# A change to a kernel

A Trainium2 kernel in raw Bass. Each change is traced through the code before it is run; then its result is given, and at the end why.

## The inputs

From the reference program:

~~~python
D_MODEL = 1024
BATCH = 1
SEQ = 256
DEPTH = 2
MLA_HEADS = 8
MLA_NOPE_DIM = 64
MLA_ROPE_DIM = 32
MLA_V_DIM = 64
MLA_Q_RANK = 384
MLA_KV_RANK = 256
MLA_QK_DIM = MLA_NOPE_DIM + MLA_ROPE_DIM
MOBA_HEADS = 8
MOBA_HEAD_DIM = 64
MOBA_WIDTH = MOBA_HEADS * MOBA_HEAD_DIM
MOBA_BLOCK = 256
MOBA_TOPK = 3
MOBA_Q_CHUNK = 16
CONV_CH = 512
CONV_WIDTH = 31
D_FF = 2816
FFN_CONV_WIDTH = 3
ATTN_Q_BLOCK = 128
ROPE_THETA = 10000.0
NORM_EPS = 1e-6
N_BRANCH = 3
D_IN = MLA_Q_RANK + MLA_KV_RANK + MLA_ROPE_DIM + 3 * MOBA_WIDTH + 2 * CONV_CH + N_BRANCH * D_MODEL
GRID_W = 64
CTX_LEN = 256
D_FF_2 = 2752
N_MOD = 9
EPS = 1e-6
D_FOURIER = D_MODEL // 2
FOURIER_CH = 128
FOURIER_GROUPS = D_FOURIER // FOURIER_CH
D_SGU = D_MODEL // 2
SGU_CH = 128
SGU_GROUPS = D_SGU // SGU_CH
CHUNK = 128
HEAD_DIM = 128
N_HEADS = D_MODEL // HEAD_DIM
N_KV_HEADS = 2
GROUP = N_HEADS // N_KV_HEADS
ROPE_AXIS_DIM = HEAD_DIM // 2
Q_BLOCK = 128
_drawn_inputs = setup_inputs
def setup_inputs(seed=0):
    out = dict(first_inputs(seed))
    for name, value in second_inputs(seed + 1).items():
        if name != "x":
            out[name + "_2"] = value
    return out
def setup_inputs(seed=0):
    import zlib
    import numpy as np
    out = dict(_drawn_inputs(seed))
    spreads = {}
    factors = {'b_mod': 2.763,
     'mix_norm_g': 6.493,
     'mla_q_norm_g': 8.0,
     'mla_kv_norm_g': 8.0,
     'mla_qn_nope_g': 8.0,
     'mla_qn_rope_g': 8.0,
     'mla_kn_nope_g': 8.0,
     'mla_kn_rope_g': 8.0,
     'moba_qn_g': 8.0,
     'moba_kn_g': 8.0,
     'conv_dw_b': 8.0,
     'conv_ln_g': 8.0,
     'conv_ln_b': 8.0,
     'b_conv_pw2': 8.0,
     'ffn_norm_g': 2.932,
     'ffn_dw_b': 6.698,
     'ctx_2': 5.134,
     'b_mod_2': 3.467,
     'g_ffn1_2': 7.798,
     'g_mix_2': 6.854,
     'g_ffn2_2': 7.69,
     'g_v_2': 8.0,
     'b_s_2': 8.0,
     'g_q_2': 8.0,
     'g_k_2': 8.0}
    for name, (base, spread) in spreads.items():
        noise = np.random.default_rng([zlib.crc32(name.encode()), seed]).standard_normal(out[name].shape)
        drawn = base * np.exp(spread * noise) if base else spread * noise
        out[name] = __import__('jax').numpy.asarray(drawn.astype(out[name].dtype))
    for name, factor in factors.items():
        out[name] = (out[name] * factor).astype(out[name].dtype)
    return out
~~~

## The kernel

This version passes the check below. Parts that the changes do not touch are left out, as marked.

~~~python
from contextlib import ExitStack
import numpy as np
import concourse.bass as bass
from concourse import mybir
P = 128
D = 1024
KD = D // P
SUMMED = KD - 2
SEQ = 256
TOK = 2 * SEQ
DEPTH = 2
D_FF, D_FF_2 = 2816, 2752
FJ = D_FF // P
HALF = D_FF_2 % P
Q_RANK, KV_RANK, ROPE_A, NOPE = 384, 256, 32, 64
HEADS = 8
CONV_CH, TAPS, FFN_TAPS = 512, 31, 3
CC = CONV_CH // P
NMOD = (6, 9)
# ... lines 20 to 29 left out
ROWS_BANK, COLS_BANK = 6, 7
# ... lines 31 to 36 left out
TWO_PI = (6.28125, 0.0019350051879882812, 3.019916050561733e-07)
MASKED = -1e30
MIXER_MODS = ([("mod1_0", g) for g in (2, 3, 4)], [("mod1_1", g) for g in (2, 3, 4)])
def mixer_guests(l, stage, c):
    _, second, third = MIXER_MODS[l]
    if stage in ("uq", "uk"):
        return second, [2 * (stage == "uk"), 2 * (stage == "uk") + 1]
    first = {"qkb": 4, "conv": 0, "gate": 4}[stage] + c - 1
# ... lines 45 to 53 left out
OWN_MODS = {
# ... lines 55 to 72 left out
GUEST_PAIRS = (3,)
# ... lines 74 to 78 left out
    at = [i for i, own_slot in enumerate(OWN_SLOTS.get(up, [])) if own_slot == slot]
# ... lines 80 to 82 left out
        before, q = CARRIED[up]
        return OWN_MODS[before][q]
    return OWN_MODS[up][OWN_SUMS[up][j]] if j in OWN_SUMS.get(up, {}) else None
def guest_at(up, j):
    groups = FFN_MODS[up]
    if up in ("up_0", "up_1"):
        q, at = divmod(j, SPREAD + 1)
# ... lines 90 to 92 left out
    for q, group in enumerate(groups):
        first = GUEST_PAIRS[q] if up in OWN_MODS else 3 + q * (FJ // len(groups))
        if first <= j < first + 3:
            return group, list(range(KD))[(j - first) * (KD // 2):(j - first + 1) * (KD // 2)]
    return None, []
def is_own(name):
# ... lines 99 to 104 stand in the diff
    return [(e, k) for k in ks for e in (0, 1)]
def late(ks, n=2):
    ks = list(ks)
    return [(e, k) for part_ in (ks[:-n], ks[-n:]) for e in (0, 1) for k in part_]
# ... lines 109 to 112 left out
def weight_blocks():
# ... lines 114 to 117 left out
    def put(name, k, n):
        if s and s[-1] is not None and is_split(s[-1][0]) != is_split(name):
            align(UB)
        s.append((name, k, n))
# ... lines 122 to 128 left out
    def quad(name, n):
        for k in range(KD):
            for e in range(4):
                put(name, k, n + e)
# ... lines 133 to 137 left out
    def mods(*groups):
        align(UB)
        for name, g in groups:
            for k in range(KD):
                for n in range(KD):
                    put(name, k, g * KD + n)
    def guests(l, stage, c=0):
        (name, g), ks = mixer_guests(l, stage, c)
# ... lines 146 to 153 left out
    def ffn(up, down, width):
        align(UB)
        for lo, hi in hidden_ranges(width):
            starts.append(len(s) // UB)
            for j in range(lo, hi):
# ... lines 159 to 165 left out
                guest, ks = guest_at(up, j)
                for k in ks:
                    for n in range(KD):
                        put(guest[0], k, guest[1] * KD + n)
                own_(own_units(up, ("pair", j)))
            first = len(s)
            pair(down, late(range(lo, hi)), 0)
            linear(down, range(lo, hi), range(2, KD))
            align(UB)
            rest = s[first:]
            del s[first:]
# ... lines 177 to 185 stand in the diff
        guests(l, "uq")
        linear(f"uk_{l}", KV_RANK // P, range(HEADS // 2))
        guests(l, "uk")
        wide(f"uv_{l}", KV_RANK // P, 4)
# ... lines 190 to 228 left out
    at, n = {}, 0
# ... lines 230 to 241 left out
        at[name] = (n, size)
# ... lines 243 to 259 left out
    at, n = {EARLY_MAT: (0, P)}, P
    for name, size in PICKS:
        at[name] = (n, size)
        n += size
    for name in CONST_MATS:
        at[name] = (n, P)
        n += P
    for name, size in TABLES:
        at[name] = (n, size)
# ... lines 269 to 272 left out
        self.known, self.found, self.n = known, {}, 0
        self.guessed = []
        self.unit = 0
    def mark(self, name=None):
        self.n += 1
        if name is not None:
            assert name not in self.found, name
            self.found[name] = (self.n, self.unit)
        return 1
    def unit_of(self, name):
        return self.known.get(name, (0, 0))[1]
    def at(self, name):
        if name not in self.known:
            self.guessed.append(name)
        return self.known.get(name, (1, 0))[0]
    def has(self, name):
        return name in self.known
def build(nc, stream, cols_d, consts_d, x_d, ctx_d, pos_d, out_d, known, bank_of):
    blocks, ffn_starts = weight_blocks()
    vcol, vcols = vector_columns()
    ccol, ccols = const_columns()
    T, A, V, G = (Steps(known.get(e, {})) for e in "TAVG")
    new_banks = {}
    ctx = ExitStack()
    with ctx:
        def sb(name, shape, dt=F32):
            return ctx.enter_context(nc.sbuf_tensor(name, shape, dt))
        def sem(name):
            return ctx.enter_context(nc.semaphore(name))
# ... lines 302 to 311 left out
        hr = sb("h_split", [P, 2, KD, TOK], F32R)
        area = placed("area", [P, FJ * TOK])
        hidr = alias("hid_split", [P, FJ * TOK], F32R, "area")
        cols = sb("cols", [P, vcols])
        consts = sb("consts", [P, ccols])
        mods_sb = sb("mods_sb", [P, 2, NMOD[1] * KD * 2])
        rows = sb("rows", [P, 512])
        amod = sb("amod", [P, 3, KD, 2])
        rs = sb("rs", [P, TOK])
        qt = sb("qt", [P, HEADS, SEQ])
        kt = sb("kt", [P, HEADS, SEQ])
        sq = sb("sq", [P, HEADS, SEQ])
        rt = sb("rt", [P, 2, TOK])
# ... lines 325 to 339 left out
        cos_a = sb("cos_a", [P, SEQ])
        sin_a = sb("sin_a", [P, SEQ])
        cos_b = sb("cos_b", [P, SEQ])
        sin_b = sb("sin_b", [P, SEQ])
        pos_i = sg2[:, 0, :].bitcast(I32)
        mats_at, tables_at = ccol[CONST_MATS[0]][0], ccol[TABLES[0][0]][0]
        later_at = vcol["g_final"][0]
        silu_c = cols[:, vcol["c"][0]:vcol["c"][0] + KD * 32].rearrange("p (k v) -> p k v", v=32)
# ... lines 348 to 350 left out
        def squared(width, k):
            return sq[:, k, :] if width == SEQ else pair_of(sq if k < 4 else kt, k % 4)
# ... lines 353 to 363 left out
        tmp = part(0, KD * TOK, k=KD, t=TOK)
# ... lines 365 to 370 left out
        lat = part(u_end + 3072, 6 * SEQ, c=6, t=SEQ)
# ... lines 372 to 385 left out
        ps = ctx.enter_context(nc.psum_tensor("ps", [P, 8, 512], F32))
        tensor_done = sem("tensor_done")
        scalar_done = sem("scalar_done")
        vector_done = sem("vector_done")
        pool_done = sem("pool_done")
        columns_landed = sem("columns_landed")
        positions_landed = sem("positions_landed")
# ... lines 393 to 396 left out
        x_landed = sem("x_landed")
# ... lines 398 to 400 left out
        def col(name, k=0, n=1):
            return cols[:, vcol[name][0] + k:vcol[name][0] + k + n]
        def mat(name):
            return consts[:, ccol[name][0]:ccol[name][0] + ccol[name][1]]
        def bank(g):
            return ps[:, bank_of.get(g, 0), :]
# ... lines 407 to 409 left out
        def as_f32(a):
            return a.bitcast(F32)
        units = len(blocks) // UB
        split_units = [u for u in range(units) if any(q is not None and is_split(q[0]) for q in blocks[u * UB:(u + 1) * UB])]
        split_index = {u: n for n, u in enumerate(split_units)}
# ... lines 415 to 417 left out
        def upcoming(state, unit, reach, ahead=HEADS_RING - 1):
            base = sum(u <= unit for u in split_units) - 1
            while state[0] < len(split_units):
                n, u = state[0], split_units[state[0]]
                if not (u <= unit or (n <= base + ahead and u <= unit + reach)):
                    break
                yield n
                state[0] += 1
        block = ctx.enter_context(nc.Block())
        @block.sync
        def _(sp):
            sp.dma_start(cols[:, 0:later_at], cols_d[:, 0:later_at]).then_inc(columns_landed, 16)
            for u in range(units):
                slot = u % RING
                if u >= RING and is_own(first_name(u - RING)):
                    sp.wait_ge(vector_done, V.at(("unit", u - RING)))
                elif u >= RING:
                    sp.wait_ge(tensor_done, T.at(("unit", u - RING)))
                if u == ffn_starts[1]:
                    sp.wait_ge(tensor_done, T.at(((("b1", 1), "at"), "o", 7)))
                    sp.dma_start(x[:, 1, :, :], ctx_d).then_inc(context_landed, 16)
                sp.dma_start(ring[:, slot, :], stream[u, :, :]).then_inc(weights_landed[slot], 16)
# ... lines 440 to 450 stand in the diff
                    sp.dma_start(consts[:, tables_at:], consts_d[:, tables_at:]).then_inc(tables_landed, 16)
            sp.wait_ge(vector_done, V.at("final"))
            sp.dma_start(out_d, tmp[:, :, 0:SEQ]).then_inc(output_stored, 16)
            sp.wait_ge(output_stored, 16)
        @block.tensor
        def _(pe):
# ... lines 457 to 459 left out
            def take_bank(g, b=None):
                if b is None:
                    b = nbank[0] % BANKS
                    nbank[0] += 1
                old = tenant.get(b)
                if old is not None:
                    wait_read(old)
                new_banks[g] = b
                tenant[b] = g[:-1] if g[-1] == "second" else g
                return ps[:, b, :]
            def take_two(g):
                if nbank[0] % 2:
                    nbank[0] += 1
                b = nbank[0] % BANKS
                take_bank((*g, "second"), b + 1)
                take_bank(g, b)
                nbank[0] += 2
                return ps[:, b, 0:SEQ], ps[:, b + 1, 0:SEQ]
# ... lines 478 to 482 left out
            def weights(name, k, n, width=1):
                while blocks[cur[0]] is None or is_own(blocks[cur[0]][0]):
                    cur[0] += 1
                b = cur[0]
                assert blocks[b] == (name, k, n), (blocks[b], name, k, n)
                u = b // UB
                slot, at = u % RING, b % UB
                split = is_split(name)
                if at == 0 and split:
                    pe.wait_ge(vector_done, V.at(("rest", split_index[u])))
                elif at == 0:
                    pe.wait_ge(weights_landed[slot], 16 * (u // RING + 1))
                cur[0] += width
                T.unit = max(T.unit, u)
                e = b + width
                last = e % UB == 0 or all(q is None for q in blocks[e:e + UB - e % UB])
                where = slice(at * P, (at + width) * P)
                w = (heads[:, split_index[u] % HEADS_RING, where], rests[:, slot, where]) if split else \
                    ring[:, slot, where]
                return w, ("unit", u) if last else None
            def product(out, lhsT, rhs, first, last, done=None, unit=None):
                if isinstance(lhsT, tuple) and len(rhs) == 3 and out.shape[1] > SEQ:
                    nc.tensor.matmul(out, lhsT[0], rhs[2], start=first, stop=False)
                    ins = nc.tensor.matmul(out[:, 0:SEQ], lhsT[1], rhs[0], start=False, stop=last)
                elif isinstance(lhsT, tuple):
                    nc.tensor.matmul(out, lhsT[0], rhs[0], start=first, stop=False)
                    nc.tensor.matmul(out, lhsT[0], rhs[1], start=False, stop=False)
                    ins = nc.tensor.matmul(out, lhsT[1], rhs[0], start=False, stop=last)
                else:
                    ins = nc.tensor.matmul(out, lhsT, rhs, start=first, stop=last)
                if unit is not None:
                    T.found[unit] = (T.n + 1, T.unit)
                if done is not None or unit is not None:
                    ins.then_inc(tensor_done, T.mark(done))
# ... lines 517 to 520 left out
            def linear(out, name, ks, n, act, done=None, ready=None):
                ks = range(ks) if isinstance(ks, int) else ks
                for k in ks:
                    if ready is not None:
                        ready(k)
                    w, unit = weights(name, k, n)
                    product(out, w, act(k), k == ks[0], k == ks[-1], done if k == ks[-1] else None, unit)
            def linear_pair(outs, name, order, n, act, dones, ready=None):
                for at, (e, k) in enumerate(order):
# ... lines 530 to 532 left out
                    w, unit = weights(name, k, n + e)
                    product(outs[e], w, act(k), at == mine[0], at == mine[-1],
                            dones[e] if at == mine[-1] else None, unit)
            def linear_quad(outs, name, n, act, dones, ready, behind=lambda k: None):
                for k in range(KD):
                    ready(k)
                    for e in range(4):
                        w, unit = weights(name, k, n + e)
                        product(outs[e], w, act(k), k == 0, k == KD - 1, dones[e] if k == KD - 1 else None, unit)
                    behind(k)
            def mean_square_half(p, v, at_tiles=(KD - 2, KD - 1), total=None):
# ... lines 544 to 551 left out
                for k in at_tiles:
                    pe.wait_ge(scalar_done, A.at((q, "sq", k)))
# ... lines 554 to 579 left out
            def h_of(k, t=slice(0, TOK)):
                return hr[:, 0, k, t], hr[:, 1, k, t]
# ... lines 582 to 587 left out
                def ready(k):
                    if k not in seen:
                        seen.add(k)
                        fn(k)
                return ready
            def mean_square(p, T_, k, first=SUMMED - 1):
# ... lines 594 to 601 left out
                else:
                    pe.wait_ge(scalar_done, A.at((p, "sq", k)))
# ... lines 604 to 608 left out
            def keep_warm(p, T_):
# ... lines 610 to 615 left out
                pe.wait_ge(scalar_done, A.at(("read", (p, "ms"))))
                spare(4 if T_ == TOK else 2)
                pe.wait_ge(vector_done, V.at((p, "hn", 0)))
                spare(1)
            def norm(p, T_, first=SUMMED - 1):
                for k in range(first, KD):
                    mean_square(p, T_, k, first)
                keep_warm(p, T_)
                return once(lambda k: pe.wait_ge(vector_done, V.at((p, "h", k))))
            def mod_rows(name, g, ks=range(KD)):
                if 0 in ks:
                    for q in last_mod:
                        pe.wait_ge(scalar_done, A.at(("read", (q, "rows"))))
                    last_mod[:] = [(name, g)]
                for k in ks:
                    for r in range(2):
                        w, unit = weights(name, k, g * KD + 4 * r, 4)
                        t = 32 * (2 * (k % 2) + r)
                        done = ((name, g), "rows") if k == KD - 1 and r == 1 else None
                        product(ps[t:t + 32, ROWS_BANK, :], silu_c[:, k, :], w, k < 2, k >= KD - 2, done, unit)
            def own_rows(name, g):
                for q in last_mod:
                    pe.wait_ge(scalar_done, A.at(("read", (q, "rows"))))
# ... lines 639 to 647 left out
            def mod_cols(name, g):
                n = 2 * NVEC[int(name[3]) - 1]
                for q in last_cols:
                    wait_read(q)
                last_cols[:] = [((name, g), "cols")]
                pe.wait_ge(scalar_done, A.at(("read", ((name, g), "rows"))))
                for q in range(4):
                    product(ps[:, COLS_BANK, q * n:(q + 1) * n], rows[:, q * P:(q + 1) * P], mat(f"pick{name[3]}"),
                            True, True, ((name, g), "cols") if q == 3 else None)
# ... lines 657 to 663 left out
            def ffn(p, up, down, T_, ready, then=None, order=(0, 1), total=None, beside=None):
                shared = T_ == SEQ
                kinds = ("up",) if shared else ("gate", "up")
                hx = lambda k: h_of(k, slice(0, T_))
                def first_pairs():
                    if shared:
                        outs = [o for j in range(2) for o in take_two((p, "up", j))]
# ... lines 671 to 674 left out
                def pair(j, outs):
                    if shared:
                        outs = (outs[0][:, 0:SEQ], outs[0][:, SEQ:TOK])
# ... lines 678 to 680 left out
                for lo, hi in hidden_ranges(T_):
                    for j in range(lo, hi):
# ... lines 683 to 688 left out
                        guest, ks = guest_at(up, j)
# ... lines 690 to 699 left out
                    outs = [take_bank((p, "down", lo, m)) for m in range(2)]
# ... lines 701 to 730 left out
            def rotate(p, c, rot, tile, raw=False):
# ... lines 732 to 734 left out
                else:
                    pe.wait_ge(vector_done, V.at((p, "hn", c)))
                product(out, mat(rot), pair_of(tile, c), True, True, (p, "rot", c))
            def attention(p, tasks, scores, values, ready, between=lambda t: None):
                ready()
                for t in range(tasks + 3):
# ... lines 741 to 751 left out
                    if t >= 3:
                        s = t - 3
                        pe.wait_ge(scalar_done, A.at((p, "ptc", s)))
# ... lines 755 to 775 stand in the diff
                mod_rows(*guests[0], range(3))
                out = take_bank((p, "latms"))
                for k in range(6):
                    pe.wait_ge(scalar_done, A.at((p, "latsq", k // 2)))
                    row = 0 if k < 3 else 1 if k < 5 else 2
                    rows_in = slice(0, P) if k < 5 else slice(64, 96)
                    product(out[0:32, 0:SEQ], mat("one_col")[rows_in, 31 - row:63 - row], sq[rows_in, k, :],
                            k == 0, k == 5, (p, "latms") if k == 5 else None)
                mod_rows(*guests[0], range(3, KD))
# ... lines 785 to 790 left out
                def guests_behind(stage, c=0):
                    group, ks = mixer_guests(l, stage, c)
# ... lines 793 to 811 left out
                outs = [take_bank((p, "va", b)) for b in range(2)]
                for k in range(2):
                    w, unit = weights(f"uv_{l}", k, 0, 4)
# ... lines 815 to 856 left out
                outs = [take_bank((p, "vb", b)) for b in range(2)]
                for k in range(KD):
                    w, unit = weights(f"vb_{l}", k, 0, 4)
# ... lines 860 to 1111 left out
        def _(act):
# ... lines 1113 to 1116 left out
            def after(S, name, ahead=True):
                if ahead:
                    for n in upcoming(state, S.unit_of(name), 5):
                        split(n)
                A.unit = max(A.unit, S.unit_of(name))
                return S.at(name)
# ... lines 1123 to 1129 left out
            def next_split():
                if state[0] < len(split_units):
                    split(state[0])
                    state[0] += 1
# ... lines 1134 to 1137 left out
                    act.wait_ge(tensor_done, T.at(("unit", split_units[n - HEADS_RING])))
                nc.scalar.activation(heads[:, n % HEADS_RING, :], ring[:, u % RING, :], ACT.Copy)\
                  .then_inc(scalar_done, A.mark(("heads", n)))
            def norm(p, T_, halves, updated, shift, rows_first=None):
                if rows_first is None:
                    nc.scalar.activation(warm[:, 0:1], col("eps"), ACT.Sqrt).then_inc(scalar_done, A.mark())
                for k in range(KD):
                    if updated is not None:
                        act.wait_ge(vector_done, after(V, updated(k)))
                    nc.scalar.activation(squared(T_, k).rearrange("p (v t) -> p v t", v=T_ // SEQ),
                                         x[:, 0:T_ // SEQ, k, :], ACT.Square)\
                      .then_inc(scalar_done, A.mark((p, "sq", k)))
                act.wait_ge(tensor_done, after(T, (p, "ms"), rows_first is None))
                nc.scalar.activation(rs[:, 0:T_], bank((p, "ms"))[:, 0:T_], ACT.Sqrt, bias=col("eps"), scale=1.0 / D)\
                  .then_inc(scalar_done, A.mark(("read", (p, "ms"))))
                if shift is None:
                    return
                if rows_first is not None:
                    mod_rows(*rows_first, False)
                for k in range(KD):
                    if rows_first is not None and k in FIRST_SPLITS:
                        next_split()
                    if rows_first is None and k == 2:
                        prepare(p)
                    act.wait_ge(vector_done, after(V, (p, "hn", k), rows_first is None))
                    for v in range(halves):
                        t = slice(v * SEQ, (v + 1) * SEQ)
                        nc.scalar.activation(hr[:, 0, k, t], tmp[:, k, t], ACT.Identity, bias=shift(k, v))\
                          .then_inc(scalar_done, A.mark((p, "hh", k) if v == halves - 1 else None))
# ... lines 1167 to 1174 left out
            def root_half(p, v):
                q = (*p, v)
                act.wait_ge(tensor_done, T.at((q, "ms")))
                nc.scalar.activation(rs[:, half(v)], bank((q, "ms"))[:, half(v)], ACT.Sqrt, bias=col("eps"), scale=1.0 / D)\
                  .then_inc(scalar_done, A.mark(("read", (q, "ms"))))
            def tiles_half(p, v, shift, behind=lambda k: None):
                q = (*p, v)
                for k in range(KD):
                    act.wait_ge(vector_done, V.at((q, "hn", k)))
                    nc.scalar.activation(hr[:, 0, k, half(v)], tile_half(k), ACT.Identity, bias=shift(k, v))\
                      .then_inc(scalar_done, A.mark((q, "hh", k)))
                    behind(k)
            def warm_root():
                nc.scalar.activation(warm[:, 0:1], col("eps"), ACT.Sqrt).then_inc(scalar_done, A.mark())
            def halved_norm(p, prev, what, shift):
                last = (prev, *what, KD - 1, 0)
                warm_root()
                for k in range(KD - 2):
                    act.wait_ge(vector_done, after(V, x_step(prev, *what, k)))
                    nc.scalar.activation(squared(TOK, k).rearrange("p (v t) -> p v t", v=2), x[:, :, k, :], ACT.Square)\
                      .then_inc(scalar_done, A.mark((p, "sq", k)))
# ... lines 1196 to 1228 left out
            def roots(p, pairs, scale=1.0, between=None):
                for c in pairs:
# ... lines 1231 to 1233 left out
                    if c - 2 in pairs:
                        act.wait_ge(vector_done, after(V, (p, "hn", c - 2)))
# ... lines 1236 to 1266 left out
            def ffn1(p, l):
                w0, b0 = vcol[f"ffn_w_{l}"][0], vcol[f"ffn_b_{l}"][0]
                def c(at, j):
                    return cols[:, at + j:at + j + 1]
                def pair(j):
# ... lines 1272 to 1275 left out
                    for ab in range(2):
                        nc.scalar.activation(zc[:, s, ab, :], halves_of((p, "up", j), j < 2)[:, ab, :], ACT.Identity,
                                             scale=c(w0 + (2 * 2 + ab) * FJ, j), bias=c(b0 + ab * FJ, j))\
# ... lines 1279 to 1293 left out
            def each_pair(T_, up, begin, finish):
                for lo, hi in hidden_ranges(T_):
                    before_pairs(next(pairs_at))
                    for j in range(lo, hi):
# ... lines 1298 to 1306 left out
                        guest, ks = guest_at(up, j)
# ... lines 1308 to 1312 left out
            def ffn2_(p, T_, up):
                los = [lo for lo, hi in hidden_ranges(T_)]
                def gate(j):
# ... lines 1316 to 1322 left out
                    A.found[("read", g)] = A.found[(p, "si", j)]
                each_pair(T_, up, gate, lambda j: hidden_heads(p, j, T_, max(q for q in los if q <= j)))
            def mod_rows(name, g, ahead=True):
                act.wait_ge(tensor_done, after(T, ((name, g), "rows"), ahead))
                if cols_before:
                    act.wait_ge(tensor_done, after(T, (cols_before[0], "cols"), ahead))
                nc.scalar.activation(rows[:, :], ps[:, ROWS_BANK, :], ACT.Copy)\
                  .then_inc(scalar_done, A.mark(("read", ((name, g), "rows"))))
                cols_before[:] = [(name, g)]
            cols_before = []
# ... lines 1333 to 1347 stand in the diff
                    copy_pair(lat[:, 2 * c:2 * c + 2, :].rearrange("p a t -> p (a t)"), (p, "lat", c), apart=c < 2)
                    own()
                    nc.scalar.activation(sq[:, 2 * c:2 * c + 2, :], lat[:, 2 * c:2 * c + 2, :], ACT.Square)\
                      .then_inc(scalar_done, A.mark((p, "latsq", c)))
                guests = MIXER_MODS[l]
                act.wait_ge(tensor_done, after(T, (p, "latms")))
                nc.scalar.activation(rs[0:32, 0:SEQ], bank((p, "latms"))[0:32, 0:SEQ], ACT.Sqrt,
# ... lines 1355 to 1360 stand in the diff
                    r = slice(64 if what == "qkb" else 0, P)
                    nc.scalar.activation(head_rows[what][r], bank(((p, what), "rms"))[r, 0:SEQ], ACT.Sqrt, bias=col("eps")[r, :])\
                      .then_inc(scalar_done, A.mark(("read", ((p, what), "rms"))))
                head_roots("qa")
                for c in range(2):
                    act.wait_ge(tensor_done, after(T, (p, "uk", c)))
                    for r in range(2):
                        nc.scalar.activation(kt[0:64, 4 * c + r:4 * c + 4:2, :], two(bank((p, "uk", c)))[64 * r:64 * r + 64], ACT.Copy)\
                          .then_inc(scalar_done, A.mark(("read", (p, "uk", c)) if r else None))
                    own()
                    for c2 in (2 * c, 2 * c + 1):
                        nc.scalar.activation(sq[0:64, 2 * c2:2 * c2 + 2, :], kt[0:64, 2 * c2:2 * c2 + 2, :], ACT.Square)\
# ... lines 1373 to 1389 left out
                nc.scalar.activation(kt[64:96, :, :], shared, ACT.Copy).then_inc(scalar_done, A.mark((p, "kr copied")))
# ... lines 1391 to 1409 left out
                if l == 0:
                    act.wait_ge(mats_landed, 16)
                    act.wait_ge(tables_landed, 16)
                    nc.scalar.activation(ident_r[:, :], mat("ident"), ACT.Copy).then_inc(scalar_done, A.mark())
                    nc.scalar.activation(mask_r[:, :], mat("mask"), ACT.Copy).then_inc(scalar_done, A.mark("mask rounded"))
# ... lines 1415 to 1428 left out
                def warm_for(function):
                    nc.scalar.activation(warm[:, 0:1], col("eps"), function).then_inc(scalar_done, A.mark())
# ... lines 1431 to 1449 left out
                nc.scalar.activation(csq[:, :, :], dwc[:, :, :], ACT.Square).then_inc(scalar_done, A.mark((p, "csq")))
                act.wait_ge(tensor_done, after(T, (p, "lnv")))
                nc.scalar.activation(rs[:, 0:SEQ], bank((p, "lnv"))[:, 0:SEQ], ACT.Sqrt, bias=col("eps"),
                                     scale=1.0 / CONV_CH)\
# ... lines 1454 to 1478 left out
                    tiles_half(first, 1, shift(0), lambda k: after(T, (prev, "down", 0, 3 + k // 3)))
# ... lines 1480 to 1551 left out
        def _(dve):
# ... lines 1553 to 1555 left out
            def step(ins, name=None):
                ins.then_inc(vector_done, V.mark(name))
                own()
            state = [0]
            def after(S, name, ahead=True):
                if ahead:
                    for n in upcoming(state, S.unit_of(name), 5):
                        split(n)
                V.unit = max(V.unit, S.unit_of(name))
                return S.at(name)
# ... lines 1566 to 1576 left out
            def next_split():
                if state[0] < len(split_units):
                    split(state[0])
                    state[0] += 1
# ... lines 1581 to 1588 left out
            def mod_cols(name, g, ahead=True):
                nv = NVEC[int(name[3]) - 1]
                l = int(name[5])
                b0 = vcol[f"b_{name}"][0]
                dve.wait_ge(tensor_done, after(T, ((name, g), "cols"), ahead))
                at = g * KD * nv
                out, bias = mods_sb[:, l, at:at + KD * nv], cols[:, b0 + at:b0 + at + KD * nv]
                src = ps[:, COLS_BANK, 0:KD * nv].rearrange("p (q r v) -> p r q v", q=4, r=2)
                step(nc.vector.tensor_tensor(out.rearrange("p (r q v) -> p r q v", q=4, r=2), src,
                                             bias.rearrange("p (r q v) -> p r q v", q=4, r=2), ALU.add),
                     ("read", ((name, g), "cols")))
                if nv == 2 and g in (2, 8):
                    step(nc.vector.tensor_scalar(out, out, 0.5, None, ALU.mult))
# ... lines 1602 to 1608 left out
                        dve.wait_ge(tensor_done, T.at((sums_before[-2], "rows")))
# ... lines 1610 to 1669 left out
            def tiles_half(p, v, slot, shift, behind=lambda k: None, k0=0, k1=KD):
# ... lines 1671 to 1676 left out
                for k in range(k0, k1):
                    if k + 1 < k1:
                        scaled(k + 1)
                    dve.wait_ge(scalar_done, A.at((q, "hh", k)))
# ... lines 1681 to 1732 left out
            def rope(p, e, tile, cos, sin, apart=None):
# ... lines 1734 to 1745 left out
                nc.vector.tensor_tensor(apart[64:P], a[64:P], b2[64:P], ALU.add).then_inc(vector_done, V.mark())
                nc.vector.tensor_tensor(tp[0:64], a[0:64], b2[0:64], ALU.add).then_inc(vector_done, V.mark())
                step(nc.vector.memset(tp[64:P], 0.0), (p, "roped", e))
            def attention(p, tasks, J, minus, between=None, last=lambda t: None):
                def first(t):
# ... lines 1751 to 1773 left out
            def each_pair(p, T_, up, begin, finish, gate, behind=lambda m: None):
                for lo, hi in hidden_ranges(T_):
                    before_pairs(next(pairs_at))
                    for j in range(lo, hi):
# ... lines 1778 to 1787 left out
                        guest, ks = guest_at(up, j)
# ... lines 1789 to 1817 left out
            def ffn2_(p, T_, up, gate):
                los = [lo for lo, hi in hidden_ranges(T_)]
                def join(j):
# ... lines 1821 to 1826 left out
                        s_, src = s_[0:HALF, :], bank(g)[HALF:2 * HALF, 0:T_]
                    else:
                        src = halves_of(g, j < 2)[:, 1, :] if T_ == SEQ else bank(g)
                    step(nc.vector.tensor_tensor(s_, s_, src, ALU.mult), (p, "gated", j))
# ... lines 1831 to 1867 stand in the diff
                        nc.vector.memset(head_columns(values[:, b, :], 64, 64), 0.0)\
                          .then_inc(vector_done, V.mark((p, "values zero") if values is vb and b else None))
                dve.wait_ge(scalar_done, after(A, ("read", (p, "latms"))))
                step(nc.vector.reciprocal(rs[0:32, 0:SEQ], rs[0:32, 0:SEQ]), (p, "latr"))
                dve.wait_ge(tensor_done, after(T, (p, "latf")))
                for k in range(5):
                    g = col(f"g_qlat_{l}", k) if k < 3 else col(f"g_kvlat_{l}", k - 3)
                    step(nc.vector.scalar_tensor_tensor(out=lat[:, k, :], in0=lat[:, k, :], scalar=g,
                                                        in1=bank((p, "latf"))[:, half(0 if k < 3 else 1)],
                                                        op0=ALU.mult, op1=ALU.mult), (p, "latn", k))
                V.found[("read", (p, "latf"))] = V.found[(p, "latn", 4)]
# ... lines 1879 to 1885 left out
                if l == 0:
                    dve.wait_ge(scalar_done, after(A, ("table", 3)))
# ... lines 1888 to 1973 left out
                def merged_rests(m):
                    dve.wait_ge(scalar_done, after(A, (p, "mergedh", m)))
                    nc.vector.tensor_tensor(hr[:, 1, m, SEQ:TOK], merged[:, m, :], as_f32(hr[:, 0, m, SEQ:TOK]),
                                            ALU.subtract).then_inc(vector_done, V.mark((p, "mergedr", m)))
# ... lines 1978 to 2098 left out
                        nc.vector.tensor_tensor(hr[:, 1, c, 0:SEQ], bank(((p, "at"), "o", c))[:, 0:SEQ],
                                                as_f32(hr[:, 0, c, 0:SEQ]), ALU.subtract)\
# ... lines 2101 to 2115 left out
    found = {"T": T.found, "A": A.found, "V": V.found, "G": G.found}
# ... lines 2117 to 2129 left out
    both = values.rearrange("p (c e d) -> p c e d", e=4, d=64)
# ... lines 2131 to 2139 left out
def x_step(p, *what):
    return ("read", (p, *what))
# ... lines 2142 to 2175 left out
    ang = np.concatenate([np.tile((row[:, None] * inv).T, (2, 1)), np.tile((colm[:, None] * inv).T, (2, 1))], 0)
# ... lines 2177 to 2179 left out
    pick1, pick2 = np.zeros((P, 2)), np.zeros((P, 4))
# ... lines 2181 to 2239 left out
    vcol, vcols = vector_columns()
    cols = np.zeros((P, vcols), f)
    def put(name, a):
        s, n = vcol[name]
        cols[:, s:s + n] = a
# ... lines 2245 to 2249 left out
    put("inv_freq_b", np.tile(inv_b, 4)[:, None])
# ... lines 2251 to 2258 left out
    scale = np.zeros((P, 1), f)
# ... lines 2260 to 2296 left out
    stream, cols, consts = _pack(w)
# ... lines 2298 to 2309 left out
    found = ({}, {})
    while True:
        before = found
        nc, found = program(*before)
# ... lines 2314 to 2318 left out
~~~

## The check

Each version is built for the chip and then run in the instruction-level simulator with its race detector on. The run must end, and the outputs must be finite and agree with the reference within bounds. A version can fail by a data race, a semaphore race, a deadlock, NaN or inf, wrong values, a read of memory that it has not written, or a refusal by the build. The simulator fills memory that was never written with NaN and refuses most reads of bytes that still belong to an earlier tile. The race detector takes semaphore waits and drains, with what follows from them, as order. Queue order serves between TensorE's matmuls and transposes, except in the row-tile case below; on another engine it does not order a compute instruction's write after an earlier compute instruction's read, whatever the distance. It also counts as data races, when nothing orders them, two engines on one PSUM bank and 32-partition quadrant, reads included; two matmuls from different row tiles of one tiling mode into one bank and quadrant; and two Pool instructions in which different Q7 cores both read or both write the same 16 partitions, the cores being counted from each operand's start partition. A wait on an engine's compute instruction covers its earlier compute instructions. Most reads of SBUF or PSUM bytes last written under another tensor's name are refused, padding included.

## Change 1, to the kernel above

~~~diff
--- before.py
+++ after.py
@@ -99,6 +99,11 @@
     return name is not None and name.endswith(":own")
 def is_split(name):
     return name is not None and not name.startswith(("mod", "uq", "uk", "uv", "pw2", "oa_", "ob_"))
+FIRST_GROUPS = (1, 0)
+FIRST_STEPS = [("rows", 2), ("rows", 3), ("tile", 0), ("tile", 1), ("split", 0), ("rows", 4), ("tile", 2), ("rows", 5),
+               ("tile", 3), ("split", 1), ("rows", 6), ("tile", 4), ("rows", 7), ("tile", 5), ("split", 2), ("tile", 6),
+               ("tile", 7), ("split", 3), ("split", 4), ("split", 5)]
+FIRST_LATENTS = {3: (0, 1), 5: (2, 3), 7: (4, 5, 6, 7)}
 def hidden_ranges(width):
     return ((0, FJ),) if width == SEQ else ((0, FJ // 2), (FJ // 2, FJ))
 def together(ks):
@@ -177,9 +182,16 @@
             for i in range(len(rest) // UB):
                 s.extend(rest[i * UB:(i + 1) * UB])
                 own_(own_units(up, ("down", lo, i - 1)))
-    mods(("mod1_0", 0), ("mod1_0", 1))
+    for n in range(KD):
+        for g in FIRST_GROUPS:
+            for k in range(KD):
+                put("mod1_0", k, g * KD + n)
+        for k in FIRST_LATENTS.get(n, ()):
+            for e in range(4):
+                put("lat_0", k, e)
     for l in range(DEPTH):
-        quad(f"lat_{l}", 0)
+        if l > 0:
+            quad(f"lat_{l}", 0)
         linear(f"lat_{l}", KD, range(4, 6))
         mods(MIXER_MODS[l][0])
         linear(f"uq_{l}", Q_RANK // P, range(HEADS))
@@ -440,11 +452,11 @@
                 if u == 0:
                     sp.dma_start(consts[:, 0:mats_at], consts_d[:, 0:mats_at]).then_inc(consts_landed, 16)
                     sp.dma_start(pos_i[:, :], pos_d).then_inc(positions_landed, 16)
-                if u == KD - 1:
+                if u == 2:
                     sp.dma_start(x[:, 0, :, :], x_d).then_inc(x_landed, 16)
                 if u == 2 * KD + 3:
                     sp.dma_start(cols[:, later_at:], cols_d[:, later_at:]).then_inc(later_columns_landed, 16)
-                if u == 2 * KD + 5:
+                if u == 2 * KD + 7:
                     sp.dma_start(consts[:, mats_at:tables_at], consts_d[:, mats_at:tables_at])\
                       .then_inc(mats_landed, 16)
                 if u == 4 * KD:
@@ -755,21 +767,51 @@
                         values(s)
                     between(t)
             pe.wait_ge(scalar_done, A.at("silu c"))
-            mod_rows("mod1_0", 0)
+            first_cols_out = take_bank(("b1", 0, "mods"))
+            def first_rows(n):
+                if n >= 2:
+                    pe.wait_ge(scalar_done, A.at(("first rows read", n - 2)))
+                for i, g in enumerate(FIRST_GROUPS):
+                    at = (n % 2) * 2 * P + i * P
+                    for k in range(KD):
+                        w, unit = weights("mod1_0", k, g * KD + n)
+                        t = 32 * (k % 4)
+                        product(ps[t:t + 32, ROWS_BANK, at:at + P], silu_c[:, k, :], w, k < 4, k >= 4,
+                                ("first rows", n) if i and k == KD - 1 else None, unit)
+            def first_cols(n):
+                pe.wait_ge(scalar_done, A.at(("first rows read", n)))
+                for i in range(2):
+                    at = (n % 2) * 2 * P + i * P
+                    product(first_cols_out[:, 4 * n + 2 * i:4 * n + 2 * i + 2], rows[:, at:at + P], mat("pick1"),
+                            True, True, ("first cols", n) if i else None)
+            def first_latents(outs, dones, ks, ready):
+                for k in ks:
+                    ready(k)
+                    for e in range(4):
+                        w, unit = weights("lat_0", k, e)
+                        product(outs[e], w, h_of(k, slice(0, SEQ)), k == 0, k == KD - 1, dones[e] if k == KD - 1 else None, unit)
+            first_rows(0)
             pe.wait_ge(consts_landed, 16)
-            mod_cols("mod1_0", 0)
-            mod_rows("mod1_0", 1, range(KD // 2))
+            first_rows(1)
+            first_cols(0)
             ready = norm(("b1", 0, "mix"), SEQ, 0)
-            mod_rows("mod1_0", 1, range(KD // 2, KD))
-            mod_cols("mod1_0", 1)
+            first_outs = [o for c in range(2) for o in take_two((("b1", 0), "lat", c))]
+            first_dones = (None, (("b1", 0), "lat", 0), None, (("b1", 0), "lat", 1))
+            for n in range(2, KD):
+                first_rows(n)
+                first_cols(n - 1)
+                if n == KD - 1:
+                    first_cols(n)
+                first_latents(first_outs, first_dones, FIRST_LATENTS.get(n, ()), ready)
             for l in range(DEPTH):
                 p = ("b1", l)
                 guests = MIXER_MODS[l]
                 if l > 0:
                     ready = norm((*p, "mix"), SEQ)
                 hx = lambda k: h_of(k, slice(0, SEQ))
-                outs = [o for c in range(2) for o in take_two((p, "lat", c))]
-                linear_quad(outs, f"lat_{l}", 0, hx, (None, (p, "lat", 0), None, (p, "lat", 1)), ready)
+                if l > 0:
+                    outs = [o for c in range(2) for o in take_two((p, "lat", c))]
+                    linear_quad(outs, f"lat_{l}", 0, hx, (None, (p, "lat", 0), None, (p, "lat", 1)), ready)
                 out = take_bank((p, "lat", 2))
                 linear(out[:, 0:SEQ], f"lat_{l}", KD, 4, hx)
                 linear(out[:, SEQ:TOK], f"lat_{l}", KD, 5, hx, (p, "lat", 2))
@@ -1333,15 +1375,40 @@
             act.wait_ge(columns_landed, 16)
             nc.scalar.activation(silu_c, silu_c, ACT.Silu)\
               .then_inc(scalar_done, A.mark("silu c"))
-            mod_rows("mod1_0", 0, False)
-            for n, t in enumerate((cos_a, sin_a, cos_b, sin_b)):
-                act.wait_ge(vector_done, after(V, ("angle", n), False))
-                nc.scalar.activation(t[:, :], t[:, :], ACT.Sin).then_inc(scalar_done, A.mark(("table", n)))
-            act.wait_ge(x_landed, 16)
+            def first_copy(n):
+                half_ = slice((n % 2) * 2 * P, (n % 2 + 1) * 2 * P)
+                act.wait_ge(tensor_done, T.at(("first rows", n)))
+                if n >= 2:
+                    act.wait_ge(tensor_done, T.at(("first cols", n - 2)))
+                nc.scalar.activation(rows[:, half_], ps[:, ROWS_BANK, half_], ACT.Copy)\
+                  .then_inc(scalar_done, A.mark(("first rows read", n)))
+            def first_norm(p):
+                first_copy(0)
+                act.wait_ge(x_landed, 16)
+                for k in range(KD):
+                    nc.scalar.activation(squared(SEQ, k), x[:, 0, k, :], ACT.Square)\
+                      .then_inc(scalar_done, A.mark((p, "sq", k)))
+                first_copy(1)
+                act.wait_ge(tensor_done, after(T, (p, "ms"), False))
+                nc.scalar.activation(rs[:, 0:SEQ], bank((p, "ms"))[:, 0:SEQ], ACT.Sqrt, bias=col("eps"), scale=1.0 / D)\
+                  .then_inc(scalar_done, A.mark(("read", (p, "ms"))))
+                for step_ in FIRST_STEPS:
+                    if step_[0] == "rows":
+                        first_copy(step_[1])
+                    elif step_[0] == "split":
+                        next_split()
+                    else:
+                        k = step_[1]
+                        act.wait_ge(vector_done, after(V, (p, "hn", k), False))
+                        nc.scalar.activation(hr[:, 0, k, 0:SEQ], tmp[:, k, 0:SEQ], ACT.Identity, bias=mods_sb[:, 0, k:k + 1])\
+                          .then_inc(scalar_done, A.mark((p, "hh", k)))
             for l in range(DEPTH):
                 p = ("b1", l)
-                norm((*p, "mix"), SEQ, 1, None if l == 0 else lambda k: x_step(("b1", l - 1, "ffn"), "down", 0, k),
-                     lambda k, v: mods_sb[:, l, k:k + 1], ("mod1_0", 1) if l == 0 else None)
+                if l == 0:
+                    first_norm((*p, "mix"))
+                else:
+                    norm((*p, "mix"), SEQ, 1, lambda k: x_step(("b1", l - 1, "ffn"), "down", 0, k),
+                         lambda k, v: mods_sb[:, l, k:k + 1])
                 if l == 0:
                     act.wait_ge(later_columns_landed, 16)
                 for c in range(3):
@@ -1355,6 +1422,9 @@
                                      bias=col("eps")[0:32, :], scale=col("lat_scale")[0:32, :])\
                   .then_inc(scalar_done, A.mark(("read", (p, "latms"))))
                 mod_rows(*guests[0])
+                for n, t in enumerate((cos_a, sin_a, cos_b, sin_b) if l == 0 else ()):
+                    act.wait_ge(vector_done, after(V, ("angle", n), False))
+                    nc.scalar.activation(t[:, :], t[:, :], ACT.Sin).then_inc(scalar_done, A.mark(("table", n)))
                 squares((p, "qa"), range(4), qt, lambda c: (p, "uq", c))
                 def head_roots(what):
                     act.wait_ge(tensor_done, after(T, ((p, what), "rms")))
@@ -1831,37 +1901,75 @@
                     V.found[("read", g)] = V.found[(p, "gated", j)]
                 each_pair(p, T_, up, join, lambda j: None, gate)
             dve.wait_ge(columns_landed, 16)
-            dve.wait_ge(positions_landed, 16)
-            step(nc.vector.tensor_copy(rs[:, 0:SEQ], pos_i[:, :]))
-            for n, (t, f, quarter) in enumerate(((cos_a, "inv_freq_a", 1), (sin_a, "inv_freq_a", 0),
-                                                 (cos_b, "inv_freq_b", 1), (sin_b, "inv_freq_b", 0))):
-                ang, k = rt[:, 0, 0:SEQ], rt[:, 1, 0:SEQ]
-                step(nc.vector.tensor_scalar(ang, rs[:, 0:SEQ], col(f), None, ALU.mult))
-                step(nc.vector.tensor_scalar(k, ang, 1.0 / (2.0 * np.pi), 0.25 * quarter, ALU.mult, ALU.add))
-                step(nc.vector.tensor_scalar(k, k, 12582912.0, None, ALU.add))
-                step(nc.vector.tensor_scalar(k, k, 12582912.0, None, ALU.subtract))
-                for part_ in TWO_PI:
-                    step(nc.vector.scalar_tensor_tensor(out=ang, in0=k, scalar=-part_, in1=ang,
-                                                        op0=ALU.mult, op1=ALU.add))
-                if quarter:
-                    step(nc.vector.tensor_scalar(ang, ang, np.pi / 2, None, ALU.add))
-                step(nc.vector.tensor_scalar(t[:, :], ang, 3.1415925, -3.1415925, ALU.min, ALU.max), ("angle", n))
             step(nc.vector.memset(kt[96:128, :, :], 0.0), "kt zero")
             step(nc.vector.memset(odd_keys[0:64, :, :], 0.0))
-            mod_cols("mod1_0", 0, False)
+            def angles():
+                dve.wait_ge(positions_landed, 16)
+                step(nc.vector.tensor_copy(rt[:, 0, SEQ:TOK], pos_i[:, :]))
+                for n, (t, f, quarter) in enumerate(((cos_a, "inv_freq_a", 1), (sin_a, "inv_freq_a", 0),
+                                                     (cos_b, "inv_freq_b", 1), (sin_b, "inv_freq_b", 0))):
+                    ang, k = rt[:, 0, 0:SEQ], rt[:, 1, 0:SEQ]
+                    step(nc.vector.tensor_scalar(ang, rt[:, 0, SEQ:TOK], col(f), None, ALU.mult))
+                    step(nc.vector.tensor_scalar(k, ang, 1.0 / (2.0 * np.pi), 0.25 * quarter, ALU.mult, ALU.add))
+                    step(nc.vector.tensor_scalar(k, k, 12582912.0, None, ALU.add))
+                    step(nc.vector.tensor_scalar(k, k, 12582912.0, None, ALU.subtract))
+                    for part_ in TWO_PI:
+                        step(nc.vector.scalar_tensor_tensor(out=ang, in0=k, scalar=-part_, in1=ang,
+                                                            op0=ALU.mult, op1=ALU.add))
+                    if quarter:
+                        step(nc.vector.tensor_scalar(ang, ang, np.pi / 2, None, ALU.add))
+                    step(nc.vector.tensor_scalar(t[:, :], ang, 3.1415925, -3.1415925, ALU.min, ALU.max), ("angle", n))
+            def first_norm(p):
+                def first_mods(n):
+                    dve.wait_ge(tensor_done, T.at(("first cols", n)))
+                    b0 = vcol["b_mod1_0"][0]
+                    for i, g in enumerate(FIRST_GROUPS):
+                        at = 4 * n + 2 * i
+                        two_ = bank(("b1", 0, "mods"))
+                        step(nc.vector.scalar_tensor_tensor(out=mods_sb[:, 0, g * KD + n:g * KD + n + 1], in0=two_[:, at:at + 1],
+                                                            scalar=cols[:, b0 + g * KD + n:b0 + g * KD + n + 1],
+                                                            in1=two_[:, at + 1:at + 2], op0=ALU.add, op1=ALU.add),
+                             ("read", ("b1", 0, "mods")) if n == KD - 1 and i else None)
+                    step(nc.vector.scalar_tensor_tensor(out=amod[:, 0, n, 0:1], in0=mods_sb[:, 0, KD + n:KD + n + 1], scalar=1.0,
+                                                        in1=col("g_mix1_0", n), op0=ALU.add, op1=ALU.mult))
+                def first_tile(k):
+                    nc.vector.scalar_tensor_tensor(out=tmp[:, k, 0:SEQ], in0=x[:, 0, k, :], scalar=amod[:, 0, k, 0:1],
+                                                   in1=rs[:, 0:SEQ], op0=ALU.mult, op1=ALU.mult)\
+                      .then_inc(vector_done, V.mark((p, "hn", k)))
+                def first_rest(k):
+                    dve.wait_ge(scalar_done, after(A, (p, "hh", k), False))
+                    nc.vector.scalar_tensor_tensor(out=hr[:, 1, k, 0:SEQ], in0=tmp[:, k, 0:SEQ], scalar=mods_sb[:, 0, k:k + 1],
+                                                   in1=as_f32(hr[:, 0, k, 0:SEQ]), op0=ALU.add, op1=ALU.subtract)\
+                      .then_inc(vector_done, V.mark((p, "h", k)))
+                first_mods(0)
+                dve.wait_ge(scalar_done, after(A, ("read", (p, "ms")), False))
+                step(nc.vector.reciprocal(rs[:, 0:SEQ], rs[:, 0:SEQ]))
+                first_tile(0)
+                first_mods(1)
+                first_tile(1)
+                for k in (0, 1):
+                    first_rest(k)
+                next_split()
+                for k in range(2, KD):
+                    first_mods(k)
+                    first_tile(k)
+                    first_rest(k)
+                    if k % 2:
+                        next_split()
+                next_split()
+                next_split()
+                angles()
             dve.wait_ge(x_landed, 16)
             for l in range(DEPTH):
                 p = ("b1", l)
                 guests = MIXER_MODS[l]
                 def scale_of_mix():
                     adapt(l, 0, 1, col(f"g_mix1_{l}", 0, KD), 0, 1)
-                def first_mods():
-                    mod_cols("mod1_0", 1, False)
-                    scale_of_mix()
                 if l > 0:
                     scale_of_mix()
-                norm((*p, "mix"), SEQ, 0, lambda k, v: mods_sb[:, l, k:k + 1], None, first_mods if l == 0 else None)
-                if l == 0:
+                    norm((*p, "mix"), SEQ, 0, lambda k, v: mods_sb[:, l, k:k + 1])
+                else:
+                    first_norm((*p, "mix"))
                     dve.wait_ge(later_columns_landed, 16)
                 for values in (va, vb):
                     for b in range(2):
~~~

### Trace

1. The hunks in diff order.
   - Constants: `FIRST_GROUPS`, `FIRST_STEPS` and `FIRST_LATENTS` are added.
   - Stream: `mod1_0` groups 1 and 0 are ordered by n, then g, then k, with `lat_0` blocks after n = 3, 5 and 7. `quad` is kept for l > 0 only.
   - SP: the x DMA moves to unit 2 and the mats DMA to unit `2 * KD + 7`.
   - PE: `first_rows` writes half banks of `ROWS_BANK` (6). `first_cols` writes bank `("b1", 0, "mods")`. `first_latents` writes four outputs from two `take_two` pairs.
   - ACT: `first_copy` moves PSUM bank 6 into `rows`. `first_norm` is added, and the sine tables move later.
   - DVE: the angles move after the norm and use `rt[:, 0, SEQ:TOK]` in place of `rs`. `first_mods`, `first_tile` and `first_rest` are added.

2. Does the stream match the consumer, given the `assert blocks[b] == (name, k, n)`? The producer puts `("mod1_0", k, g * KD + n)` for g = 1 then 0, with k inner. `first_rows(n)` takes `weights("mod1_0", k, g * KD + n)` in the same nesting. After n = 3 both sides have `lat_0` with k = 0, 1 and e = 0..3. After n = 5 they have k = 2, 3, and after n = 7 they have k = 4..7. The first trip, n = 3 and the last trip all agree. `UB` is set in a left-out line. With 8 blocks to a unit, each n takes 2 units, and the split units are 8, 13, 18, 19, then 20 and 21 for `linear(..., range(4, 6))`. That makes six, the number of "split" entries in `FIRST_STEPS`. DVE calls `next_split` once after k = 0, 1, then at k = 3, 5, 7, then twice, which is also six. This closes.

3. Are the accumulation flags in bank 6 right? With `t = 32 * (k % 4)`, k = 0..3 start quadrants 0..3, and k = 4..7 add to and stop the same quadrants. The i = 1 group starts after i = 0 has finished. Its `first_mm` clears the bits of bank × quadrant and not the data, so the finished columns of i = 0 stay. All of these use 128 contraction rows, so no two row tiles meet. The values close.

4. Who orders bank 6 between PE and ACT? PE issues `first_rows(0)`, `pe.wait_ge(consts_landed, 16)`, `first_rows(1)`.
   - For n = 0, `at` is 0 and 128, so columns 0:256 are written.
   - For n = 1, `at` is 256 and 384, so columns 256:512 of the same bank are written, in all four quadrants.
   - The only ACT wait in `first_rows` is under `if n >= 2:`, so n = 1 has none.
   - ACT runs `first_copy(0)`: `act.wait_ge(tensor_done, T.at(("first rows", 0)))`, then it reads `ps[:, ROWS_BANK, 0:256]` on 128 partitions.

5. Can another wait order that pair? `consts_landed` comes from an SP DMA issued at u == 0, which waits for no ACT instruction. The weights of `first_rows(1)` wait on `weights_landed`. SP recycles a slot after `T.at(("unit", u - RING))`, a TensorE count. No printed edge runs from the copy to these matmuls. ACT also does not wait for `("first rows", 1)` before the copy of n = 0. So the copy and the sixteen matmuls of n = 1 are unordered.

6. Do disjoint columns save it? The Trainium skill's PSUM page says that a TensorE write with a ScalarE read on one bank × 32-partition quadrant collides even at disjoint columns, and gives the rule to guard by bank × quadrant. The check counts such a pair as a data race. The two halves are 1 KiB each of one 2 KiB bank, so double buffering inside the bank does not separate the engines. Finding: a bank conflict on the first pair.

7. Does it repeat for middle trips? `first_rows(2)` waits for `("first rows read", 0)`. `first_cols(1)` waits for read 1, but it is issued after `first_rows(2)`. `first_copy(1)` waits for `("first rows", 1)` only. In between, `norm` makes PE wait only for `A.at((p, "sq", k))`, and ACT issues those squares before `first_copy(1)`, so nothing puts copy 1 before `first_rows(2)`. That pair is open too. For n = 3, `first_rows(3)` waits for read 1, while copy 2 follows rows 2. `first_cols(2)`, which waits for read 2, is issued only after `first_rows(3)`. Copy 2 against rows 3 is open again. Rows 5 against copy 4 has the same shape.

8. Is the column bank guarded? `first_cols(n)` writes the bank of `("b1", 0, "mods")` after an ACT wait only. DVE's `first_mods(1)` waits for `("first cols", 1)` and reads that bank. PE can meanwhile issue `first_cols(2)` in trip n = 3, after `("first rows read", 2)`. ACT reaches that read without DVE's `first_mods(1)`, since `("rows", 2)` and `("rows", 3)` stand before `("tile", 0)`. This is a second PE/DVE bank conflict.

9. Are the operands of `first_mods` legal? It gives `in0=two_[:, at:at + 1]` and `in1=two_[:, at + 1:at + 2]`, both PSUM tensor inputs. The `scalar` comes from `cols`. The Trainium skill's PSUM page allows a VectorE instruction one PSUM tensor input; a second is read as zeros with no error reported. `in1` carries the sum of the odd quadrants, if `pick1` separates even from odd as its two columns suggest (its fill is left out). On the chip the modulation would lose half of its k tiles. Whether the builder refuses this form is not shown; the page describes silence. A value error would appear only at the end of the run.

10. Can the new order deadlock before any race? `keep_warm` returns at once for `("b1", 0, "mix")`, so it waits for nothing here. For tile 0 DVE needs `("first cols", 0)`, issued before the norm, and the root, which follows copies 0 and 1. ACT "rows 4" needs `first_rows(4)`, behind latents k = 0, 1. Those need h 0, h 1 and the first rest. These come from tiles 0, 1 and split 0, which stand earlier in `FIRST_STEPS`. Rows 6 needs h 3 and rest 1, from tiles 2, 3 and split 1, also earlier. The latents after n = 7 wait for tiles that need only cols 6 and 7, issued before them. No cycle.

11. Are the DVE and ACT neighbours ordered? `first_tile` reads `amod` and `rs` after `step`, which calls `own()`. `first_rest` reads `tmp` after `(p, "hh", k)`, and ACT marks that after waiting for `(p, "hn", k)`. x is covered through ACT's `x_landed` and the root. The angle source `rt[:, 0, SEQ:TOK]` is disjoint from `ang` and `k`. These close. The lifetime of `pos_i` in `sg2` before `angles()` depends on left-out lines.

12. Weighing: the PE/ACT conflict on bank 6 is met first, between copy 0 and rows 1, with nothing printed ordering them on any schedule. The conflict on the column bank follows. The doubled PSUM input would give wrong values later, unless the build rejects it, which is the chief alternative. The forecast is a data race reported on the PSUM bank.

Verdict before the run: it fails with a data race (chance of passing: 3 in 100).

### Result

The version was refused by the build.

~~~text
ValueError: I-22423: both tensor inputs of this Vector instruction are in PSUM, and the engine takes the second as zeros. Copy one of them to SBUF first
  line 2424, in kernel: r = run_bass_kernel_spmd(nc, [arrays], core_ids=[0])
~~~

## Trying a fix

Step 9: I-22423 is `first_mods`, whose `in0` and `in1` are both slices of PSUM `two_`. Exchanging `scalar` and `in1` leaves one PSUM tensor and the same sum. Behind the refusal wait the races of steps 4, 7 and 8; each needs a reader's wait, supplied too.

~~~diff
--- before.py
+++ after.py
@@ -770,6 +770,6 @@
             first_cols_out = take_bank(("b1", 0, "mods"))
             def first_rows(n):
-                if n >= 2:
-                    pe.wait_ge(scalar_done, A.at(("first rows read", n - 2)))
+                if n >= 1:
+                    pe.wait_ge(scalar_done, A.at(("first rows read", n - 1)))
                 for i, g in enumerate(FIRST_GROUPS):
                     at = (n % 2) * 2 * P + i * P
@@ -781,4 +781,6 @@
             def first_cols(n):
                 pe.wait_ge(scalar_done, A.at(("first rows read", n)))
+                if n >= 1:
+                    pe.wait_ge(vector_done, V.at(("first mods", n - 1)))
                 for i in range(2):
                     at = (n % 2) * 2 * P + i * P
@@ -1928,9 +1930,11 @@
                         two_ = bank(("b1", 0, "mods"))
                         step(nc.vector.scalar_tensor_tensor(out=mods_sb[:, 0, g * KD + n:g * KD + n + 1], in0=two_[:, at:at + 1],
-                                                            scalar=cols[:, b0 + g * KD + n:b0 + g * KD + n + 1],
-                                                            in1=two_[:, at + 1:at + 2], op0=ALU.add, op1=ALU.add),
+                                                            scalar=two_[:, at + 1:at + 2],
+                                                            in1=cols[:, b0 + g * KD + n:b0 + g * KD + n + 1],
+                                                            op0=ALU.add, op1=ALU.add),
                              ("read", ("b1", 0, "mods")) if n == KD - 1 and i else None)
                     step(nc.vector.scalar_tensor_tensor(out=amod[:, 0, n, 0:1], in0=mods_sb[:, 0, KD + n:KD + n + 1], scalar=1.0,
-                                                        in1=col("g_mix1_0", n), op0=ALU.add, op1=ALU.mult))
+                                                        in1=col("g_mix1_0", n), op0=ALU.add, op1=ALU.mult),
+                         ("first mods", n))
                 def first_tile(k):
                     nc.vector.scalar_tensor_tensor(out=tmp[:, k, 0:SEQ], in0=x[:, 0, k, :], scalar=amod[:, 0, k, 0:1],
~~~

A pointer scalar does not count as a tensor input, so the refusal should go. Rows n now follow copy n - 1, and columns n follow `first_mods(n - 1)`, so no two engines share either bank. Each new wait names work that `FIRST_STEPS` and the Vector order reach without later TensorE work, so no cycle is expected. What remains are left-out lines: `spare`, the lifetime of `pos_i`, and the fill of `pick1`. Chance of passing: 71 in 100.

The patched version passed the check.

The run confirms that the build takes a `scalar` from PSUM and that the values agree; the patched version was not run on a chip. The patch cures the refusal. "the same sum" holds up to rounding, as the bias is now added last. That races "wait" behind the refusal was not shown: no run made the exchange of operands without the added waits. Where no earlier wait ruled it out, these waits give up the overlap of rows n with copy n - 1 and of columns n with `first_mods(n - 1)`. For "no two engines share either bank": they still share both, in turn.

## Why change 1 failed

The deciding rule is on the PSUM page of the Trainium skill: a VectorE instruction may take at most one tensor input from PSUM, and pointer scalars do not count. The refusal comes from the build, before any simulation, so no timing enters. The kernel before the change kept the rule: its `mod_cols` added one PSUM view, `src`, to `bias`, a slice of `cols`.

On a chip. The build refuses this version, so no program exists and nothing reaches a chip.

The trace in hindsight. Step 9 found the two PSUM inputs and cited the rule, but held that "a value error would appear only at the end of the run" and left open whether the build refuses the form. Step 12 named a rejection by the build as the chief alternative, yet ranked the simulated bank conflict first. The printed operands already break an operand rule, the check lists a refusal by the build, and a build precedes every simulated access, so this fault had to be weighed first.

Step 10 also says that the latents after n = 7 need only cols 6 and 7. Their tiles 4 to 7 need cols 4 to 7, which are all issued before them, so its conclusion is unaffected.

Steps 4 to 8 name bank conflicts that the printed waits leave open; whether the detector would report them was not run. The patched version closes them: rows n wait for copy n - 1, and cols n wait for `("first mods", n - 1)`. At n = 4 and n = 6 for the rows the latents issued before them already gave that order.

To carry over. When a change gives a Vector instruction two tensor inputs, trace each to its memory: two tensor inputs in PSUM break an operand rule that the build enforces, while a pointer scalar in PSUM does not count. A build refusal ranks ahead of any race.
